# A change to a kernel

A Trainium2 kernel in raw Bass. Each change is traced through the code before it is run; then its result is given, and at the end why.

## The inputs

From the reference program:

~~~python
D_MODEL = 2048
BATCH = 1
SEQ = 512
DEPTH = 1
D_MIX = D_MODEL
W_POOL = D_MIX // 4
W_CONV = D_MIX // 4
W_DSA = D_MIX // 4
W_NSA = D_MIX - W_POOL - W_CONV - W_DSA
HEAD_DIM = 128
POOL_WINDOWS = (2, 4, 8, 16)
N_POOL_GROUPS = len(POOL_WINDOWS)
POOL_GROUP = W_POOL // N_POOL_GROUPS
CONV_WIDTH = 31
DSA_HEADS = W_DSA // HEAD_DIM
IDX_HEADS = 8
IDX_DIM = 64
DSA_TOPK_MAX = 256
NSA_HEADS = W_NSA // HEAD_DIM
NSA_CMP_BLOCK = 32
NSA_CMP_STRIDE = 16
NSA_SEL_BLOCK = 64
NSA_SEL_TOPK = 16
NSA_WINDOW = 512
Q_BLOCK = 128
D_FF = ((8 * D_MODEL + 3 * 256 - 1) // (3 * 256)) * 256
DN_ALPHA = (2 * DEPTH) ** 0.25
DN_BETA = (8 * DEPTH) ** -0.25
ATTN_SCALE = HEAD_DIM ** -0.5
IDX_SCALE = (IDX_HEADS * IDX_DIM) ** -0.5
IN_SIZES = (
    W_POOL,
    W_CONV, W_CONV,
    W_DSA, HEAD_DIM, HEAD_DIM,
    IDX_HEADS * IDX_DIM, IDX_DIM, IDX_HEADS,
    W_NSA,
    HEAD_DIM, HEAD_DIM,
    HEAD_DIM, HEAD_DIM,
    HEAD_DIM, HEAD_DIM,
    NSA_HEADS * 3,
)
def setup_inputs(seed: int = 0) -> dict:
    key = jax.random.key(seed)
    ks = jax.random.split(key, 24)
    L = DEPTH
    def nrm(k, shape, scale):
        return jax.random.normal(k, shape, jnp.float32) * scale
    return {
        'x': nrm(ks[0], (BATCH, SEQ, D_MODEL), 1.0),
        'w_in': nrm(ks[1], (L, D_MODEL, D_IN), D_MODEL ** -0.5),
        'w_out': nrm(ks[2], (L, D_MIX, D_MODEL), D_MIX ** -0.5 * DN_BETA),
        'pool_w': nrm(ks[3], (L, N_POOL_GROUPS, POOL_GROUP, POOL_GROUP), POOL_GROUP ** -0.5),
        'pool_scale': 1.0 + nrm(ks[4], (L, W_POOL), 0.1),
        'conv_w': nrm(ks[5], (L, CONV_WIDTH, W_CONV), CONV_WIDTH ** -0.5),
        'conv_b': nrm(ks[6], (L, W_CONV), 0.02),
        'conv_ln_g': 1.0 + nrm(ks[7], (L, W_CONV), 0.05),
        'conv_ln_b': nrm(ks[8], (L, W_CONV), 0.02),
        'conv_pw_w': nrm(ks[9], (L, W_CONV, W_CONV), W_CONV ** -0.5),
        'conv_pw_b': nrm(ks[10], (L, W_CONV), 0.02),
        'cmp_pos_k': nrm(ks[11], (L, NSA_CMP_BLOCK, HEAD_DIM), 0.1),
        'cmp_pos_v': nrm(ks[12], (L, NSA_CMP_BLOCK, HEAD_DIM), 0.1),
        'cmp_k_w1': nrm(ks[13], (L, NSA_CMP_BLOCK * HEAD_DIM, HEAD_DIM), (NSA_CMP_BLOCK * HEAD_DIM) ** -0.5),
        'cmp_k_w2': nrm(ks[14], (L, HEAD_DIM, HEAD_DIM), HEAD_DIM ** -0.5),
        'cmp_v_w1': nrm(ks[15], (L, NSA_CMP_BLOCK * HEAD_DIM, HEAD_DIM), (NSA_CMP_BLOCK * HEAD_DIM) ** -0.5),
        'cmp_v_w2': nrm(ks[16], (L, HEAD_DIM, HEAD_DIM), HEAD_DIM ** -0.5),
        'ln1_g': 1.0 + nrm(ks[17], (L, D_MODEL), 0.05),
        'ln1_b': nrm(ks[18], (L, D_MODEL), 0.02),
        'ln2_g': 1.0 + nrm(ks[19], (L, D_MODEL), 0.05),
        'ln2_b': nrm(ks[20], (L, D_MODEL), 0.02),
        'w_gate_up': nrm(ks[21], (L, D_MODEL, 2 * D_FF), D_MODEL ** -0.5),
        'w_down': nrm(ks[22], (L, D_FF, D_MODEL), D_FF ** -0.5 * DN_BETA),
    }
def setup_inputs(seed=0):
    import zlib
    import numpy as np
    out = dict(_drawn_inputs(seed))
    spreads = {}
    factors = {'conv_b': 8.0,
     'conv_ln_g': 6.256,
     'conv_ln_b': 24.303,
     'conv_pw_b': 8.0,
     'cmp_pos_k': 8.0,
     'cmp_pos_v': 7.445,
     'cmp_k_w1': 4.116,
     'cmp_k_w2': 4.119,
     'ln1_b': 2.731,
     'ln2_b': 2.875,
     'pool_scale': 3.813}
    for name, (base, spread) in spreads.items():
        noise = np.random.default_rng([zlib.crc32(name.encode()), seed]).standard_normal(out[name].shape)
        drawn = base * np.exp(spread * noise) if base else spread * noise
        out[name] = jnp.asarray(drawn.astype(out[name].dtype))
    for name, factor in factors.items():
        out[name] = (out[name] * factor).astype(out[name].dtype)
    return out
~~~

## The kernel

This version passes the check below. Parts that the changes do not touch are left out, as marked.

~~~python
from collections import namedtuple
from contextlib import ExitStack
import numpy as np
import concourse.bass as bass
from concourse import mybir
F32 = mybir.dt.float32
F32R = mybir.dt.float32r
ALU = mybir.AluOpType
ACT = mybir.ActivationFunctionType
AX = mybir.AxisListType
P = 128
SEQ = 512
D_MODEL = 2048
KT = D_MODEL // P
TT = SEQ // P
D_FF = 5632
HEADS = 4
# ... lines 18 to 20 left out
CMP_BLOCK, CMP_STRIDE = 32, 16
N_CMP = (SEQ - CMP_BLOCK) // CMP_STRIDE + 1
ALPHA = 2.0 ** 0.25
LN_EPS = 1e-5
ATTN_SCALE = float(P) ** -0.5
IDX_SCALE = float(IDX_HEADS * IDX_DIM) ** -0.5
SLOPES_DSA = [2.0 ** -(2 * h + 1) for h in range(HEADS)]
SLOPES_NSA = [2.0 ** -(2 * h + 2) for h in range(HEADS)]
MASKED = -1e30
PICKED = -3e38
SLAB = 2048
C_POOL, C_A, C_G, C_DQ, C_IQ, C_IK, C_NQ, C_NG = 0, 512, 1024, 1536, 2304, 2816, 2888, 4168
W_IKW, W_NG = IDX_DIM + IDX_HEADS, 3 * HEADS
N_IDX, N_IKWG, N_CONV, N_POOL, N_QKV = 0, 4, 5, 13, 17
N_IN = 33
N_OUT = 16
FF_CHUNKS = D_FF // P
FF_GROUPS = FF_CHUNKS // 4
S_IQ, S_IKWG, S_CONV, S_SPARE, S_POOL, S_DQ, S_DK, S_DV, S_NQ = 0, 4, 5, 9, 10, 14, 18, 19, 20
S_CK, S_CV, S_SK, S_SV, S_WK, S_WV = 24, 25, 26, 27, 28, 29
N_SLOTS = 30
CONV_OUT = [S_SPARE, S_CONV, S_CONV + 1, S_CONV + 2]
CONV_BANKS = [2, 3, 4, 5]
VEC_ROWS = CONV_WIDTH + 5
V_CB, V_LG, V_LB, V_PB, V_PS = range(CONV_WIDTH, VEC_ROWS)
UNITS = [(S_DQ + h, S_DK, S_DV, SLOPES_DSA[h]) for h in range(HEADS)]
for _h in range(HEADS):
    UNITS += [(S_NQ + _h, S_SK, S_SV, SLOPES_NSA[_h]), (S_NQ + _h, S_WK, S_WV, SLOPES_NSA[_h])]
N_UNITS = len(UNITS)
N_TILES = N_UNITS * TT
SLAB_OF = {S_POOL + g: N_POOL + g for g in range(4)}
SLAB_OF.update({S_DQ + s: N_QKV + s for s in range(16)})
T_SLOTS = [S_IQ, S_IQ + 1, S_IQ + 2, S_IQ + 3, S_IKWG, S_CONV + 3, S_CONV, S_CONV + 1]
RING = len(T_SLOTS)
EARLY = 6
TURN_LAG = EARLY
WEIGH_LAG = TURN_LAG + 2
OUT_LAG = WEIGH_LAG + 1
LO_LAG = OUT_LAG + 1
X1_BANKS = [0, 1, 2, 3, 4, 5, 0, 1, 2, 3, 6, 7, 0, 1, 2, 3]
SEL_OFF = [None, 0, 2 * P, 5 * P]
# ... lines 62 to 67 stand in the diff
PER_GROUP = 36
S_ORDER = ("s1", "s2", "s4", "s3")
TAIL_SLOTS = ((0, 22), (2, 22), (4, 83), (5, 83), (1, 22), (3, 22), (0, 23), (2, 23))
Chunk = namedtuple("Chunk", "m q at k1 k2 par h col")
def chunk_of(g, c, ahead=0):
    return Chunk(g * 4 + (c + 4 * ahead), g * PER_GROUP + (CHUNK_AT[c] + PER_GROUP * ahead), CHUNK_AT[c],
                 g * 32 + (16 * (1 + c // 2) + 32 * ahead), g * 128 + (16 * (1, 2, 3, 8)[c] + 128 * ahead), c % 2,
                 (c + 2) % 4, g * (4 * P) + (c + 2 + 4 * ahead) * P)
def head_of(u):
    return u if u < HEADS else HEADS + (u - HEADS) // 2
def closes_head(u):
    return u < HEADS or (u - HEADS) % 2 == 1
def build(nc, x, w_in, w_out, pool_w, pool_scale, conv_w, conv_b, conv_ln_g, conv_ln_b, conv_pw_w,
          conv_pw_b, cmp_pos_k, cmp_pos_v, cmp_k_w1, cmp_k_w2, cmp_v_w1, cmp_v_w2, ln1_g, ln1_b,
          ln2_g, ln2_b, w_gate_up, w_down, out):
    with ExitStack() as ctx:
        def sb(name, shape, dt=F32, where=ctx):
            return where.enter_context(nc.sbuf_tensor(name, shape, dt))
# ... lines 86 to 103 stand in the diff
                return sb(name, shape, F32, mixing)
            proj = sbm("proj", [P, N_SLOTS, SEQ])
            dist = sbm("dist", [P, SEQ])
            sel = sbm("sel", [P, 9 * P])
            pt = sbm("pt", [P, 2, 13 * P])
            blk = sbm("blk", [P, 2, CMP_BLOCK * CMP_BLOCK])
            cmp_p = sbm("cmp_p", [P, 16 * N_CMP])
            vecs = sbm("vecs", [P, 4, VEC_ROWS])
            pos = sbm("pos", [P, 2 * CMP_BLOCK])
            iwg = sbm("iwg", [P, TT, W_IKW + W_NG])
            cmp_dist = sbm("cmp_dist", [P, TT * N_CMP])
            cmp_kT = sbm("cmp_kT", [P, N_CMP])
            cmp_h = sbm("cmp_h", [P, 2, N_CMP])
            cmp_v = sbm("cmp_v", [N_CMP, P])
            w2 = sbm("w2", [P, 2, P])
            inv_count = sbm("inv_count", [P, 16])
            top8 = sbm("top8", [P, 8])
            row_max = sbm("row_max", [P, RING])
            neg_max = sbm("neg_max", [P, RING])
            row_sum = sbm("row_sum", [P, RING])
            row_inv = sbm("row_inv", [P, RING])
            cmp_m = sbm("cmp_m", [P, 16])
            cmp_r = sbm("cmp_r", [P, 16])
        feed = ExitStack()
        feed_ctx = ctx.enter_context(feed)
        acc = sb("acc", [P, TT, D_MODEL], F32, feed)
# ... lines 130 to 135 stand in the diff
            ln1_bias = sb("ln1_bias", [P, D_MODEL], F32, first_norm)
        s4_scope = ExitStack()
        with s4_scope:
# ... lines 139 to 153 stand in the diff
        pos_nat = sel[0:2 * CMP_BLOCK, SEQ:SEQ + P]
        later = cmp_p[:, 0:P]
        ones = cmp_p[:, P:2 * P]
        ik_high = blk[64:128, 0, 0:SEQ]
        relu_ring = pt[:, :, :].rearrange("p a b -> p (a b)")[:, 0:6 * SEQ].rearrange("p (r s) -> p r s", r=6)
        squares = relu_ring
        rstd_conv = proj[:, S_CONV + 3, :]
# ... lines 161 to 178 stand in the diff
        s_hi = {"s1": xs_1[:, :, 0, :], "s2": xs_2[:, :, 0, :], "s4": xs_4[:, :, 0, :],
                "s3": act_hi[:, 0:kh, HALF_TOKS:SEQ]}
        s_lo_part = {"s1": xs_1[:, :, 1, :], "s2": xs_2[:, :, 1, :], "s4": xs_4[:, :, 1, :],
                     "s3": act_lo[:, 0:kh, HALF_TOKS:SEQ]}
        s_source = {"s1": s_nat, "s2": s2_nat, "s4": s_nat, "s3": s_nat}
        p1_temp = [temps[:, i, :] for i in range(2)]
        p5_temp, p6_temp, p67_temp = (temps[:, i, :] for i in (2, 3, 4))
        silu_g = temps[:, 1:3, :].rearrange("p a n -> p (a n)")
        hid = temps[:, 3:5, :].rearrange("p a n -> p (a n)")
        r1 = [psum[:, 4 + i, 0:HALF_TOKS] for i in range(2)]
        r2, r3 = psum[:, 6, 0:HALF_TOKS], psum[:, 7, 0:HALF_TOKS]
        pt_flat = pt[:, :, :].rearrange("p a b -> p (a b)")
        aux_weights = {"v0": proj[:, S_IQ:S_IQ + 4, :].rearrange("p k s -> p (k s)"), "v1": raw[:, 1, :],
                       "pool": pt_flat[:, 0:SEQ], "pw": pt_flat[:, SEQ:SEQ + SLAB]}
        raw_loaded = [sem(f"raw_loaded{i}") for i in range(2)]
        aux_loaded = {name: sem(f"aux_loaded_{name}") for name in aux_weights}
        aux_used = sem("aux_used")
        split_begun = sem("split_begun")
        hi_done = sem("hi_done")
        split_done = sem("split_done")
        slab_done = sem("slab_done")
        x_loaded = [sem(f"x_loaded{i}") for i in range(TT)]
        small_loaded = sem("small_loaded")
        const_ready = sem("const_ready")
        ident_ready = sem("ident_ready")
        xt_done = sem("xt_done")
        xt_hi = sem("xt_hi")
        xt_lo = sem("xt_lo")
        bank_free = [sem(f"bank_free{i}") for i in range(2)]
        vec_t = sem("vec_t")
        vec_ready = sem("vec_ready")
        iwg_t = sem("iwg_t")
        iwg_ready = sem("iwg_ready")
        gates_ready = sem("gates_ready")
        ik_dup = sem("ik_dup")
        logit_done = sem("logit_done")
        relu_done = sem("relu_done")
        relu_used = sem("relu_used")
        dve = sem("dve")
        conv_out = sem("conv_out")
# ... lines 219 to 280 left out
        hi_ready = sem("hi_ready")
# ... lines 282 to 308 left out
        N_AUX = 2
        FF0 = N_IN + N_OUT
# ... lines 311 to 313 left out
        def tile_ready(eng, group, slab, i):
            if i < TT - 1:
                eng.wait_ge(tile_done, group * (TT - 1) + (i + 1))
            else:
                eng.wait_ge(slab_done, slab + 1)
        block = ctx.enter_context(nc.Block())
        @block.sync
        def _(sp):
            def load(slot, src, shape_k):
                dst = raw[:, slot, 0:shape_k * (SLAB // shape_k)].rearrange("p (k n) -> p k n", k=shape_k)
                nc.sync.dma_start(dst, src).then_inc(raw_loaded[slot], 16)
# ... lines 325 to 328 left out
            for h in range(2):
                dst = raw[:, 0, h * (SLAB // 2):(h + 1) * (SLAB // 2)].rearrange("p (k n) -> p k n", n=P)
                nc.sync.dma_start(dst, win[:, h * (KT // 2):(h + 1) * (KT // 2), C_IQ:C_IQ + P])\
# ... lines 332 to 334 left out
            load(1, win[:, :, C_IQ + P:C_IQ + 2 * P], KT)
            rows = ((conv_w[0], 0, CONV_WIDTH), (conv_b, V_CB, 1), (conv_ln_g, V_LG, 1),
                    (conv_ln_b, V_LB, 1), (conv_pw_b, V_PB, 1), (pool_scale, V_PS, 1))
            for src, at, n in rows:
                nc.sync.dma_start(sel[at:at + n, 0:SEQ], src).then_inc(small_loaded, 16)
# ... lines 340 to 343 left out
            for n in (2, 3):
                sp.wait_ge(split_done, n - 1)
                load(n % 2, win[:, :, C_IQ + n * P:C_IQ + (n + 1) * P], KT)
            sp.wait_ge(split_done, N_IKWG - 1)
            ikwg = raw[:, 0, 0:KT * (W_IKW + W_NG)].rearrange("p (k n) -> p k n", k=KT)
            nc.sync.dma_start(ikwg[:, :, 0:W_IKW], win[:, :, C_IK:C_IK + W_IKW]).then_inc(raw_loaded[0], 16)
            nc.sync.dma_start(ikwg[:, :, W_IKW:], win[:, :, C_NG:C_NG + W_NG]).then_inc(raw_loaded[0], 16)
            with sp.Fori(0, 4) as c:
                sp.wait_ge(split_done, 2 * c + (N_CONV - 1))
                load(1, win[:, :, bass.ds(c * P + C_G, P)], KT)
                sp.wait_ge(split_done, 2 * c + N_CONV)
                load(0, win[:, :, bass.ds(c * P + C_A, P)], KT)
            def pairs(count, first, column):
                with sp.Fori(0, count) as c:
                    sp.wait_ge(split_done, 2 * c + (first - 1))
                    load(1, win[:, :, bass.ds(c * (2 * P) + column, P)], KT)
                    sp.wait_ge(split_done, 2 * c + first)
                    load(0, win[:, :, bass.ds(c * (2 * P) + (column + P), P)], KT)
# ... lines 362 to 365 left out
            def aux_load(name, src, k):
                dst = aux_weights[name].rearrange("p (k n) -> p k n", k=k)
                nc.sync.dma_start(dst, src).then_inc(aux_loaded[name], 16)
# ... lines 369 to 392 left out
            def gate_up(first, chunk):
                for u in range(2):
                    sp.wait_ge(split_done, first + (u - 1))
                    load((u + 1) % 2, wgu[:, :, bass.ds(chunk * P + u * D_FF, P)], KT)
            gate_up(FF0, 0)
            sp.wait_ge(split_done, FF0 + 2)
            gate_up(FF0 + 2, 1)
            def block_load(slot, k_half, column):
                dst = raw_slot[slot].rearrange("p (k n) -> p k n", n=P)
                nc.sync.dma_start(dst, wgu[:, k_half * kh:(k_half + 1) * kh, column]).then_inc(block_loaded[slot], 16)
# ... lines 403 to 410 left out
            def load_down(slot, group, d):
                dst = raw_slot[slot].rearrange("p (k n) -> p k n", n=SEQ)
                n, half = d // 2, d % 2
                nc.sync.dma_start(dst, wdown[:, bass.ds(group * 4 + 2 * half, 2), n * SEQ:(n + 1) * SEQ])\
# ... lines 415 to 421 left out
            sp.wait_ge(split_done, FF0 + 3)
            load_b11(2 * P, 0)
            load_b11(3 * P, 1)
            sp.wait_ge(split_done, FF0 + 4)
# ... lines 426 to 504 left out
        def _(pool):
# ... lines 506 to 509 left out
            def split(slot, loads, n, words=SLAB, dst=None, used=-1):
                hi, lo = dst or (w_hi[:, slot, 0:words], w_lo[:, slot, 0:words])
                pool.wait_ge(raw_loaded[slot], loads)
                if used == -1 and not (isinstance(n, int) and n < 2):
                    used = n - 1
                if not (isinstance(used, int) and used <= 0):
                    pool.wait_ge(slab_done, used)
                nc.gpsimd.sem_inc(split_begun, 1)
                nc.gpsimd.tensor_scalar(hi, raw[:, slot, 0:words], 1.0, 1.0, ALU.mult, ALU.mult)\
                    .then_inc(hi_done, 1)
                pool.wait_ge(hi_done, n + 1)
                nc.gpsimd.tensor_tensor(lo, raw[:, slot, 0:words], hi.bitcast(F32), ALU.subtract)\
                    .then_inc(split_done, 1)
            for h in range(2):
                cols = slice(h * (SLAB // 2), (h + 1) * (SLAB // 2))
                pool.wait_ge(half_loaded[h], 16)
                nc.gpsimd.tensor_scalar(w_hi[:, 0, cols], raw[:, 0, cols], 1.0, 1.0, ALU.mult, ALU.mult)\
                    .then_inc(half_hi, 1)
                pool.wait_ge(half_hi, h + 1)
                nc.gpsimd.tensor_tensor(w_lo[:, 0, cols], raw[:, 0, cols], w_hi[:, 0, cols].bitcast(F32),
# ... lines 530 to 546 left out
            nc.gpsimd.memset(eps[:, :], LN_EPS).then_inc(const_ready, 1)
# ... lines 548 to 552 left out
            split(1, 16, 1)
            split(0, 16, 2)
            split(1, 32, 3)
            split(0, 48, N_IKWG, KT * (W_IKW + W_NG))
            with pool.Fori(0, (N_IN - N_CONV) // 2) as c:
                split(1, c * 16 + 48, 2 * c + N_CONV)
                split(0, c * 16 + 64, 2 * c + (N_CONV + 1))
            odd = 16 * (N_IN // 2 + N_AUX // 2)
            even = 16 * (N_IN // 2 + 1 + N_AUX // 2)
            def normalise(g):
                u, i = g // TT, g % TT
                p = proj[:, T_SLOTS[g % RING], 0:(i + 1) * P]
                inv = row_inv[:, g % RING:g % RING + 1]
                pool.wait_ge(inv_ready, g + 1)
                if u < HEADS:
                    ins = nc.gpsimd.tensor_scalar(p, p, inv, 1.0, ALU.mult, ALU.mult)
                else:
                    col = W_IKW + 3 * ((u - HEADS) // 2) + 1 + (u - HEADS) % 2
                    ins = nc.gpsimd.tensor_scalar(p, p, inv, iwg[:, i, col:col + 1], ALU.mult, ALU.mult)
                ins.then_inc(prob_ready, 1)
            def split_piece(m, c):
                slot, cols = (m + 1) % 2, slice(c * SLAB // 4, (c + 1) * SLAB // 4)
                n_piece = 4 * m + c + 1
                if c == 0:
                    pool.wait_ge(raw_loaded[slot], (even, odd)[slot] + 16)
                    pool.wait_ge(slab_done, N_IN)
                nc.gpsimd.tensor_scalar(w_hi[:, slot, cols], raw[:, slot, cols], 1.0, 1.0,
                                        ALU.mult, ALU.mult).then_inc(piece_hi, 1)
                pool.wait_ge(piece_hi, n_piece)
                nc.gpsimd.tensor_tensor(w_lo[:, slot, cols], raw[:, slot, cols],
                                        w_hi[:, slot, cols].bitcast(F32), ALU.subtract).then_inc(piece_lo, 1)
                if c == 3:
                    pool.wait_ge(piece_lo, n_piece)
                    nc.gpsimd.sem_inc(hi_done, 1)
                    nc.gpsimd.sem_inc(split_done, 1)
            pool.wait_ge(gates_ready, 1)
            for g in range(N_TILES):
                normalise(g)
                piece = g // TT - 2
                if g % TT == 0 and 0 <= piece < 8:
                    split_piece(piece // 4, piece % 4)
            def split_pairs(first, end):
                with pool.Fori(first, end) as c:
                    split(1, c * 16 + (odd + 16), 2 * c + N_IN)
                    split(0, c * 16 + (even + 16), 2 * c + (N_IN + 1))
            ff_pair = N_OUT // 2
            split_pairs(1, ff_pair - 1)
            split(1, odd + 16 * ff_pair, FF0 - 2)
# ... lines 601 to 608 stand in the diff
                nc.gpsimd.tensor_tensor(late[piece][1], raw_slot[TAIL_SLOTS[4 + piece][0]],
                                        late[piece][0].bitcast(F32), ALU.subtract).then_inc(late_low, 1)
        @block.tensor
        def _(pe):
            def passes(out_ap, stat_hi, stat_lo, mov_hi, mov_lo, first, last):
                nc.tensor.matmul(out_ap, stat_hi, mov_hi, start=first, stop=False)
                nc.tensor.matmul(out_ap, stat_hi, mov_lo, start=False, stop=False)
                return nc.tensor.matmul(out_ap, stat_lo, mov_hi, start=False, stop=last)
            pe.wait_ge(ident_ready, 1)
            def turn_x(i):
                pe.wait_ge(x_loaded[i], 16)
                for q in range(4):
                    g = 4 * i + q
                    if g >= 6:
                        pe.wait_ge(xt_lo, g - 5)
                    for k in range(4):
                        mm = nc.tensor.transpose(psum[:, 2 + g % 6, k * P:(k + 1) * P],
                                                 x_nat[:, i, (4 * q + k) * P:(4 * q + k + 1) * P], ident[:, :])
                    mm.then_inc(xt_done, 1)
            def feature_slab(bank, slot, ready, m=P):
                pe.wait_ge(split_done, ready)
                for k in range(KT):
                    cols = slice(k * m, (k + 1) * m)
                    mm = passes(psum[0:m, bank, :], w_hi[:, slot, cols], w_lo[:, slot, cols],
                                act_hi[:, k, :], act_lo[:, k, :], k == 0, k == KT - 1)
                return mm
            def proj_slab(n, m=P, free=None):
                parity = n % 2 if isinstance(n, int) else None
                if free is not None:
                    pe.wait_ge(bank_free[parity], free)
                feature_slab(parity, parity, n + 1, m).then_inc(slab_done, 1)
            def proj_pairs(first, count):
                with pe.Fori(0, count) as c:
                    for b in (1, 0):
                        pe.wait_ge(bank_free[b], c + ((first - 1) // 2 + (1 - b)))
                        feature_slab(b, b, 2 * c + (first + 2 - b)).then_inc(slab_done, 1)
            half_toks = SEQ // 2
            turn_x(0)
            turn_x(1)
            for half in range(2):
                pe.wait_ge(xt_lo, 8 * half + 8)
                toks = slice(half * half_toks, (half + 1) * half_toks)
                for k in range(KT):
                    if half == 0 and k % (KT // 2) == 0:
                        pe.wait_ge(half_lo, k // (KT // 2) + 1)
                    cols = slice(k * P, (k + 1) * P)
                    mm = passes(psum[:, 0, toks], w_hi[:, 0, cols], w_lo[:, 0, cols],
                                act_hi[:, k, toks], act_lo[:, k, toks], k == 0, k == KT - 1)
                    if half == 0 and k in (KT // 2 - 1, 3 * KT // 4 - 1):
                        turn_x(2 if k < KT // 2 else 3)
            mm.then_inc(slab_done, 1)
# ... lines 660 to 677 left out
            for e in range(3 * IDX_HEADS):
# ... lines 679 to 681 left out
                half = slice(64 * (h % 2), 64 * (h % 2) + 64)
                keys = proj[0:64, S_IKWG, 0:(i + 1) * P] if h % 2 == 0 else ik_high[:, 0:(i + 1) * P]
                nc.tensor.matmul(psum[:, 2 + e % 4, 0:(i + 1) * P], proj[half, S_IQ + h // 2, i * P:(i + 1) * P],
# ... lines 685 to 717 left out
            def mix_product(m):
# ... lines 719 to 726 left out
                for c in range(4):
                    at = c * SEQ + (chunk - 4) * P
                    mm = nc.tensor.matmul(psum[:, bank, :], aux_weights["pw"][:, at:at + P], proj[:, CONV_OUT[c], :],
# ... lines 730 to 801 left out
            def ring(slab):
                return w_hi[:, slab % 2, :], w_lo[:, slab % 2, :]
            def out_tile(n, part, i, slab):
                toks, out_ap = slice(i * P, (i + 1) * P), psum[:, 4 * (n % 2) + i, :]
                w_h, w_l = slab
                for k in range(4):
                    t, cols = 4 * part + k, slice(k * SEQ, (k + 1) * SEQ)
                    first_mm, last_mm = t == 0, t == KT - 1
# ... lines 810 to 813 left out
            for g in range(TURN_LAG, N_TILES + WEIGH_LAG):
                i = g - (N_TILES + WEIGH_LAG - TT)
                if i >= 0:
# ... lines 817 to 822 left out
                    if i == TT - 1:
                        mm.then_inc(slab_done, 1)
# ... lines 825 to 841 left out
            for n in range(3):
                for part in range(1 if n == 0 else 0, 4):
# ... lines 844 to 847 left out
                    for i in range(TT):
# ... lines 849 to 851 left out
                        if i == TT - 1:
                            mm.then_inc(slab_done, 1)
                        elif part == 3:
                            mm.then_inc(tile_done, 1)
            for part in range(2):
# ... lines 857 to 862 left out
                mm.then_inc(slab_done, 1)
            def turn_x1(i):
                pe.wait_ge(x1_ready[i], 1)
                for q in range(4):
                    e = 4 * i + q
                    if e >= 6:
                        pe.wait_ge(x1_lo, e - 5)
                    elif e >= 4:
                        pe.wait_ge(tile_added, TILES0 + 12 + (e - 4) + 1)
                    for k in range(4):
                        mm = nc.tensor.transpose(psum[:, X1_BANKS[e], k * P:(k + 1) * P],
                                                 acc[:, i, (4 * q + k) * P:(4 * q + k + 1) * P], ident[:, :])
                    mm.then_inc(x1_t, 1)
            pe.wait_ge(split_done, FF0 - 1)
            for i in range(TT):
                if i == TT - 1:
                    turn_x1(0)
                for part, slab in ((2, ring(FF0 - 2)), (3, spare_slot)):
                    if part == 3:
                        pe.wait_ge(split_done, FF0)
                        if i == TT - 1:
                            turn_x1(1)
                    mm = out_tile(3, part, i, slab)
                    if i == TT - 1:
                        mm.then_inc(slab_done, 1)
                    elif part == 3:
                        mm.then_inc(tile_done, 1)
            def turn_s(e):
                source = s_source[S_ORDER[e]]
                for t in range(2):
                    pe.wait_ge(s_natural, 2 * e + t + 1)
                    for q in range(2):
                        b = 2 * t + q
                        if e > 0:
                            pe.wait_ge(s_low, 4 * (e - 1) + b + 1)
                        for k in range(4):
                            mm = nc.tensor.transpose(psum[:, b, k * P:(k + 1) * P],
                                                     source[:, t, (4 * q + k) * P:(4 * q + k + 1) * P], ident[:, :])
                        mm.then_inc(s_t, 1)
            for half in range(2):
# ... lines 903 to 909 stand in the diff
                        mm = passes(psum[:, 4 + u, toks], w_hi[:, 1 - u, cols], w_lo[:, 1 - u, cols],
                                    act_hi[:, k, toks], act_lo[:, k, toks], k == 0, k == KT - 1)
                        if half == 0 and v == 1 and k in (KT // 2 - 1, 3 * KT // 4 - 1):
                            turn_x1(2 if k < KT // 2 else 3)
                        if half == 1 and v == 1 and k == KT // 2 - 1:
                            turn_s(0)
                    if half == 1:
                        mm.then_inc(slab_done, 1)
            for u in range(2):
# ... lines 919 to 925 stand in the diff
                mm.then_inc(slab_done, 1)
            pe.wait_ge(hid_ready, 1)
            nc.tensor.sem_inc(c11_done, 2)
            early, after = slice(0, HALF_TOKS), slice(HALF_TOKS, SEQ)
            def product(ch, e, out_ap, mov_hi, mov_lo, opens):
                pe.wait_ge(lo_ready, ch.q + e + 1)
                stat_hi, stat_lo = ring_hi(ch.at + e), ring_lo(ch.at + e)
                for k in range(kh):
                    cols = slice(k * P, (k + 1) * P)
                    nc.tensor.matmul(out_ap, stat_hi[:, cols], mov_hi[:, k, :], start=opens and k == 0, stop=False,
                                     skip_group_check=not opens)
                    nc.tensor.matmul(out_ap, stat_hi[:, cols], mov_lo[:, k, :], start=False, stop=False,
                                     skip_group_check=not opens)
                    mm = nc.tensor.matmul(out_ap, stat_lo[:, cols], mov_hi[:, k, :], start=False, stop=k == kh - 1,
                                          skip_group_check=not opens)
                mm.then_inc(gran_done, 1)
            def chunk(ch, first=False):
                pe.wait_ge(c11_done, ch.m + 1)
                product(ch, 0, r1[ch.par], act_hi[:, 0:kh, early], act_lo[:, 0:kh, early], True)
                pe.wait_ge(c12_done, ch.m + 1)
                if first:
                    pe.wait_ge(s_low, 4)
                product(ch, 1, r3, s_hi["s1"], s_lo_part["s1"], True)
                pe.wait_ge(c21_done, ch.m + 1)
                if first:
                    pe.wait_ge(s_low, 8)
                product(ch, 2, r2, s_hi["s2"], s_lo_part["s2"], True)
                pe.wait_ge(p5_copied, ch.m + 1)
                if first:
                    pe.wait_ge(s_low, 12)
                product(ch, 3, r3, s_hi["s4"], s_lo_part["s4"], False)
                pe.wait_ge(p6_copied, ch.m + 1)
                if first:
                    pe.wait_ge(s_low, 16)
                product(ch, 4, r2, s_hi["s3"], s_lo_part["s3"], False)
                pe.wait_ge(p1_copied, ch.m + 1)
                product(ch, 5, r1[ch.par], act_hi[:, kh:KT, early], act_lo[:, kh:KT, early], False)
                pe.wait_ge(p67_copied, ch.m + 1)
                product(ch, 6, r2, act_hi[:, kh:KT, after], act_lo[:, kh:KT, after], False)
            def down_products(i, k, stat, w_h, w_l, col):
# ... lines 966 to 969 left out
            def down(g, pieces, ahead=0):
                for d in pieces:
                    n, half = d // 2, d % 2
# ... lines 973 to 975 left out
                    for i in range(TT):
                        if half == 0:
                            pe.wait_ge(tile_added, g * 16 + (4 * n + TILES0 + 12 + i + 1 + 16 * ahead))
                        for k in (2 * half, 2 * half + 1):
# ... lines 980 to 982 left out
                        elif half == 1:
# ... lines 984 to 1001 left out
            for e in range(16):
# ... lines 1003 to 1011 left out
                for k in range(4):
# ... lines 1013 to 1021 left out
                    w_h, w_l = late[piece - 4] if piece >= 4 else (ring_hi(first_at + piece), ring_lo(first_at + piece))
# ... lines 1023 to 1025 left out
        def _(act):
# ... lines 1027 to 1032 left out
            def copy_out(n, slot, scale=1.0, rows=P):
                act.wait_ge(slab_done, n + 1)
                nc.scalar.activation(proj[0:rows, slot, :], psum[0:rows, n % 2, :], ACT.Copy,
                                     scale=scale).then_inc(bank_free[n % 2], 1)
            def conv_gate(c):
                n = N_CONV + 2 * c
                act.wait_ge(slab_done, n + 1)
# ... lines 1040 to 1075 left out
            nc.scalar.activation(rstd_conv, psum[:, 3, :], ACT.Sqrt, bias=eps[:, :]).then_inc(std_ready, 1)
# ... lines 1077 to 1123 left out
                cols = slice(h * TT * N_CMP, (h + 1) * TT * N_CMP)
                nc.scalar.activation(cmp_p[:, cols], cmp_p[:, cols], ACT.Exp, scale=SLOPES_NSA[h])\
                    .then_inc(cmp_exp, 1)
            def turned(g):
                u, i = g // TT, g % TT
                act.wait_ge(tr_done, g + 1)
                if i == 0 and u >= 2:
                    act.wait_ge(pv_done, u - 1)
                dst = pt[:, u % 2, :].rearrange("p (b s) -> p b s", s=P)[:, i:i + 3 * i + 1:3, :]
                nc.scalar.copy(dst, psum[:, 4 + g % 2, 0:(i + 1) * P].rearrange("p (b s) -> p b s", s=P))\
                    .then_inc(pt_ready, 1)
            def head_out(u):
                if closes_head(u):
                    o = head_of(u)
                    act.wait_ge(pv_done, u + 1)
                    nc.scalar.copy(act_hi[:, MIX_ORDER[8 + o], :], psum[:, 6 + o % 2, :]).then_inc(mix_hi, 1)
            for g in range(TURN_LAG, N_TILES + OUT_LAG):
                if TURN_LAG <= g < N_TILES + TURN_LAG:
                    turned(g - TURN_LAG)
                if EARLY <= g < N_TILES:
                    exponentials(g)
                if g >= OUT_LAG and (g - OUT_LAG) % TT == TT - 1:
                    head_out((g - OUT_LAG) // TT)
            def deviation(i, half):
                act.wait_ge(var_ready, TT * half + i + 1)
                nc.scalar.activation(std[:, i:i + 1], moments[:, i, 1:2], ACT.Sqrt, bias=eps[:, :])\
                    .then_inc(std_done, 1)
            def x1_high(i):
                for q in range(4):
                    e = 4 * i + q
                    act.wait_ge(x1_t, e + 1)
                    nc.scalar.copy(act_hi[:, 4 * q:4 * q + 4, i * P:(i + 1) * P],
                                   psum[:, X1_BANKS[e], :].rearrange("p (k s) -> p k s", k=4)).then_inc(x1_hi, 1)
            deviation(0, 0)
            deviation(1, 0)
            x1_high(0)
            x1_high(1)
            deviation(2, 0)
            deviation(3, 0)
# ... lines 1163 to 1169 stand in the diff
            def s_high_parts(e):
                for b in range(4):
                    t, q = b // 2, b % 2
                    act.wait_ge(s_t, 4 * e + b + 1)
                    nc.scalar.copy(s_hi[S_ORDER[e]][:, 4 * q:4 * q + 4, t * P:(t + 1) * P],
                                   psum[:, b, :].rearrange("p (k s) -> p k s", k=4)).then_inc(s_high, 1)
            def residual(i):
                nc.scalar.mul(acc[:, i, :], acc[:, i, :], ALPHA).then_inc(scaled, 1)
            def high(at, src):
                nc.scalar.copy(ring_hi(at), src).then_inc(hi_ready, 1)
            def chunk_high(ch, e):
                if e == 0:
                    act.wait_ge(block_loaded[2 + ch.par], ch.k1)
                elif e in (1, 2):
                    act.wait_ge(t_ready, ch.m * 4 + e)
                elif e == 3:
                    act.wait_ge(block_loaded[4], ch.k2)
                elif e == 4:
                    act.wait_ge(t_ready, ch.m * 4 + 3)
                elif e == 5:
                    act.wait_ge(block_loaded[5], ch.k2)
                else:
                    act.wait_ge(t_ready, ch.m * 4 + 4)
                high(ch.at + e, raw_slot[(2 + ch.par, 2 + ch.par, 2 + ch.par, 4, ch.par, 5, 2 + ch.par)[e]])
            def down_high(g, d):
                act.wait_ge(block_loaded[4 + d % 2], g * 128 + 16 * (4 + d // 2))
                high(DOWN_AT + d, raw_slot[4 + d % 2])
            def tail_high(d):
                slot, loads = TAIL_SLOTS[d]
                act.wait_ge(block_loaded[slot], 16 * loads)
                if d < 4:
                    high(CHUNK_AT[1] + 7 + d, raw_slot[slot])
                else:
                    nc.scalar.copy(late[d - 4][0], raw_slot[slot]).then_inc(hi_ready, 1)
            def tail_pair(d):
                tail_high(d)
                tail_high(4 + d)
            def early_high(h, ready):
                act.wait_ge(h1_ready, ready)
                nc.scalar.copy(h_part(h, 0)[:, 0:HALF_TOKS], p6_temp).then_inc(hid_hi, 1)
            def after_high(h, ready):
                act.wait_ge(h2_ready, ready)
                nc.scalar.copy(h_part(h, 0)[:, HALF_TOKS:SEQ], p67_temp).then_inc(hid_hi, 1)
# ... lines 1213 to 1267 left out
            act.wait_ge(slab_done, FF0 + 4)
# ... lines 1269 to 1271 left out
            nc.scalar.copy(h_part(1, 0)[:, 0:HALF_TOKS], p6_temp).then_inc(hid_hi, 1)
# ... lines 1273 to 1288 left out
        def _(ve):
# ... lines 1290 to 1308 left out
            def conv_value(c):
                n = N_CONV + 2 * c + 1
                copied(ve, n - 1)
                ve.wait_ge(slab_done, n + 1)
# ... lines 1313 to 1367 left out
            for g in range(4):
# ... lines 1369 to 1373 left out
                for s in range(g + 1):
                    step, dst = 2 ** s, bufs[s % 2]
                    nc.vector.tensor_copy(dst[:, 0:step], src[:, 0:step])
                    link(nc.vector.tensor_tensor(dst[:, step:], src[:, step:], src[:, 0:SEQ - step], ALU.add))
                    src = dst
# ... lines 1379 to 1402 left out
            for kv, slot in enumerate((S_CK, S_CV)):
                copied(ve, SLAB_OF[slot])
                src = proj[:, slot, :].rearrange("p (c b) -> p b c", b=CMP_STRIDE)
                dst = blk[:, kv, :].rearrange("p (l c) -> p l c", c=CMP_BLOCK)
                for a in range(2):
                    rows = slice(CMP_STRIDE * a, CMP_STRIDE * (a + 1))
                    at = pos[:, kv * CMP_BLOCK + CMP_STRIDE * a:kv * CMP_BLOCK + CMP_STRIDE * (a + 1)]
                    nc.vector.tensor_tensor(dst[:, rows, 0:N_CMP], src[:, :, a:a + N_CMP],
                                            at.unsqueeze(2).to_broadcast([P, CMP_STRIDE, N_CMP]),
# ... lines 1412 to 1474 left out
            flat = cmp_p[:, :].rearrange("p (h e) -> p h e", h=HEADS)
            rows = cmp_p[:, :].rearrange("p (e c) -> p e c", c=N_CMP)
            ve.wait_ge(cmp_logit, 1)
            link(nc.vector.tensor_tensor(flat, psum[:, 0, 0:16 * N_CMP].rearrange("p (h e) -> p h e", h=HEADS),
# ... lines 1479 to 1534 left out
            def rstd_of(i, half):
                ve.wait_ge(std_done, TT * half + i + 1)
                link(nc.vector.reciprocal(rstd[:, i:i + 1], std[:, i:i + 1]))
# ... lines 1538 to 1540 left out
            def centre(i, cols, count, half):
                ve.wait_ge(var_ready, count)
                y = acc[:, i, cols]
                link(nc.vector.scalar_tensor_tensor(out=y, in0=y, scalar=moments[:, i, 0:1],
                                                    in1=gains[half][:, cols], op0=ALU.subtract, op1=ALU.mult))
            def scale_and_shift(i, cols, count, done, half):
                ve.wait_ge(rstd_ready, count)
                y = acc[:, i, cols]
                nc.vector.scalar_tensor_tensor(out=y, in0=y, scalar=rstd[:, i:i + 1], in1=biases[half][:, cols],
# ... lines 1550 to 1586 left out
            def first_half(i):
                return acc[:, i, 0:GRAN]
            def second_half(i):
                return acc[:, i, GRAN:D_MODEL]
# ... lines 1591 to 1601 left out
            def chunk_low(ch, e):
                b11, b12, b22, b21 = raw_slot[2 + ch.par], raw_slot[ch.par], raw_slot[4], raw_slot[5]
                low(ch.q + e, ring_hi(ch.at + e), ring_lo(ch.at + e), (b11, b11, b11, b22, b12, b21, b11)[e])
# ... lines 1605 to 1622 left out
            def early_low(h, count):
                ve.wait_ge(hid_hi, count)
                nc.vector.tensor_tensor(h_part(h, 1)[:, 0:HALF_TOKS], p6_temp,
                                        h_part(h, 0)[:, 0:HALF_TOKS].bitcast(F32), ALU.subtract).then_inc(hid_lo, 1)
            def after_low(h, count):
                ve.wait_ge(hid_hi, count)
                nc.vector.tensor_tensor(h_part(h, 1)[:, HALF_TOKS:SEQ], p67_temp,
                                        h_part(h, 0)[:, HALF_TOKS:SEQ].bitcast(F32), ALU.subtract).then_inc(hid_lo, 1)
# ... lines 1631 to 1674 left out
            combine(0, s_nat, lambda t: first_half(2 + t), lambda t: second_half(2 + t), ALU.add)
            ve.wait_ge(s_natural, 2)
            combine(1, s2_nat, lambda t: s_nat[:, t, :], first_half, ALU.subtract)
# ... lines 1678 to 1680 left out
            combine(2, s_nat, second_half, lambda t: s2_nat[:, t, :], ALU.subtract)
            ve.wait_ge(slab_done, FF0 + 2)
# ... lines 1683 to 1688 left out
            combine(3, s_nat, first_half, lambda t: first_half(2 + t), ALU.subtract)
# ... lines 1690 to 1693 left out
            ve.wait_ge(slab_done, FF0 + 4)
# ... lines 1695 to 1717 left out
            for e in range(16):
# ... lines 1719 to 1722 left out
                if n == 3:
                    moments_of(i)
                    width = SEQ if i == TT - 1 else D_MODEL
                    for at in range(0, D_MODEL, width):
                        cols = slice(at, at + width)
                        centre(i, cols, TT + i + 1, 1)
                        if at == 0:
# ... lines 1730 to 1747 left out
~~~

## The check

Each version is built for the chip and then run in the instruction-level simulator with its race detector on. The run must end, and the outputs must be finite and agree with the reference within bounds. A version can fail by a data race, a semaphore race, a deadlock, NaN or inf, wrong values, a read of memory that it has not written, or a refusal by the build. The simulator fills memory that was never written with NaN and refuses most reads of bytes that still belong to an earlier tile.

## Change 1, to the kernel above

~~~diff
--- before.py
+++ after.py
@@ -62,6 +62,7 @@
 MIX_ORDER = [0, 1, 4, 5, 6, 7, 2, 3] + list(range(8, 16))
 MIX_BANKS = [4, 5, 6, 7, 4, 5, 6, 7]
 GRAN = SLAB // 2
+SHIFT = 8
 HALF_TOKS = SEQ // 2
 CHUNK_AT = (0, 7, 14, 29)
 DOWN_AT = 21
@@ -86,18 +87,19 @@
         def sem(name):
             return ctx.enter_context(nc.semaphore(name))
         psum = ctx.enter_context(nc.psum_tensor("psum", [P, 8, SEQ], F32))
+        eps = sb("eps", [P, 1])
+        std = sb("std", [P, TT])
+        w_room = sb("w_room", [P, 4 * SLAB + P + SHIFT], F32R)
+        w_hi, w_lo = (w_room[:, SHIFT + at:SHIFT + at + 2 * SLAB].rearrange("p (s n) -> p s n", s=2)
+                      for at in (0, 2 * SLAB + P))
         act = sb("act", [P, 2, KT, SEQ], F32R)
         act_hi, act_lo = act[:, 0, :, :], act[:, 1, :, :]
-        w_hi = sb("w_hi", [P, 2, SLAB], F32R)
-        w_lo = sb("w_lo", [P, 2, SLAB], F32R)
         raw = sb("raw", [P, 2, SLAB])
         stats = sb("stats", [P, TT, 4, 6])
         moments = sb("moments", [P, TT, 2])
         rstd = sb("rstd", [P, TT])
         shift = sb("shift", [P, TT])
-        std = sb("std", [P, TT])
         ident = sb("ident", [P, P])
-        eps = sb("eps", [P, 1])
         mixing = ExitStack()
         with mixing:
             def sbm(name, shape):
@@ -130,6 +132,17 @@
         raw_c = sb("raw_c", [P, 2, GRAN], F32, feed)
         temps = sb("temps", [P, 5, HALF_TOKS], F32, feed)
         h01 = sb("h01", [P, 2, 2, SEQ], F32R, feed)
+        s_scope = ExitStack()
+        with s_scope:
+            s_nat = sb("s_nat", [P, 2, GRAN], F32, s_scope)
+        h23 = sb("h23", [P, 2, 2, SEQ], F32R, feed)
+        s2_scope = ExitStack()
+        with s2_scope:
+            below_s2 = sb("below_s2", [P, 2 * SLAB + SHIFT], F32, s2_scope)
+            s2_nat = sb("s2_nat", [P, 2, GRAN], F32, s2_scope)
+        x_room = sb("x_room", [P, 4 * SLAB + SHIFT], F32R, feed)
+        xs_1, xs_2 = (x_room[:, SHIFT + at:SHIFT + at + 2 * SLAB].rearrange("p (k a n) -> p k a n", a=2, n=HALF_TOKS)
+                      for at in (0, 2 * SLAB))
         first_norm = ExitStack()
         with first_norm:
             ln1_gain = sb("ln1_gain", [P, D_MODEL], F32, first_norm)
@@ -139,15 +152,6 @@
             xs_4 = sb("xs_4", [P, KT // 2, 2, HALF_TOKS], F32R, s4_scope)
         ln2_gain = sb("ln2_gain", [P, D_MODEL], F32, feed)
         ln2_bias = sb("ln2_bias", [P, D_MODEL], F32, feed)
-        xs_1 = sb("xs_1", [P, KT // 2, 2, HALF_TOKS], F32R, feed)
-        s2_scope = ExitStack()
-        with s2_scope:
-            s2_nat = sb("s2_nat", [P, 2, GRAN], F32, s2_scope)
-        xs_2 = sb("xs_2", [P, KT // 2, 2, HALF_TOKS], F32R, feed)
-        s_scope = ExitStack()
-        with s_scope:
-            s_nat = sb("s_nat", [P, 2, GRAN], F32, s_scope)
-        h23 = sb("h23", [P, 2, 2, SEQ], F32R, feed)
         gains, biases = (ln1_gain, ln2_gain), (ln1_bias, ln2_bias)
         x_nat = proj[:, 0:16, :].rearrange("p (i k) s -> p i (k s)", i=TT)
         vec_nat = sel[0:VEC_ROWS, 0:SEQ]
@@ -161,18 +165,16 @@
         tmp_a, tmp_b = blk[:, 0, 0:SEQ], blk[:, 0, SEQ:2 * SEQ]
         cmp_pre = proj[0:N_CMP, S_IKWG, 0:2 * P]
         cmp_pT = blk[0:N_CMP, :, :].rearrange("c a b -> c (a b)").rearrange("c (h s) -> c h s", h=HEADS)
-        flat_1, flat_2 = (t[:, :, :, :].rearrange("p k a n -> p (k a n)") for t in (xs_1, xs_2))
-        spare_slot = (flat_1[:, 0:SLAB], flat_1[:, SLAB:2 * SLAB])
-        late = [(flat[:, at:at + GRAN], flat[:, at + GRAN:at + 2 * GRAN])
-                for flat in (flat_1, flat_2) for at in (0, 2 * GRAN)]
+        spare_slot = (x_room[:, SHIFT:SHIFT + SLAB], x_room[:, SHIFT + SLAB:SHIFT + 2 * SLAB])
+        late = [(x_room[:, at:at + GRAN], x_room[:, at + GRAN:at + 2 * GRAN]) for at in range(0, 8 * GRAN, 2 * GRAN)]
         raw_slot = [raw[:, i // 2, (i % 2) * GRAN:(i % 2 + 1) * GRAN] for i in range(4)] + \
             [raw_c[:, i, :] for i in range(2)]
         def ring_hi(at):
-            r = (at + 2) % 4
-            return w_hi[:, r // 2, (r % 2) * GRAN:(r % 2 + 1) * GRAN]
+            r = at % 4
+            return w_room[:, r * GRAN:r * GRAN + GRAN]
         def ring_lo(at):
-            r = (at + 2) % 4
-            return w_lo[:, r // 2, (r % 2) * GRAN:(r % 2 + 1) * GRAN]
+            r = at % 4
+            return w_room[:, P + (4 + r) * GRAN:P + (4 + r) * GRAN + GRAN]
         def h_part(j, part):
             return (h01, h23)[j // 2][:, part, j % 2, :]
         kh = KT // 2
@@ -601,8 +603,8 @@
             split(0, even + 16 * ff_pair, FF0 - 1, dst=spare_slot, used=0)
             split(0, even + 16 * (ff_pair + 1), FF0, used=FF0 - 2)
             split(1, odd + 16 * (ff_pair + 1), FF0 + 1, used=FF0)
-            split(1, odd + 16 * (ff_pair + 2), FF0 + 2)
-            split(0, even + 16 * (ff_pair + 2), FF0 + 3)
+            split(1, odd + 16 * (ff_pair + 2), FF0 + 2, dst=(w_hi[:, 0, :], w_lo[:, 0, :]))
+            split(0, even + 16 * (ff_pair + 2), FF0 + 3, dst=(w_hi[:, 1, :], w_lo[:, 1, :]))
             first_tail = (FF_GROUPS - 1) * PER_GROUP + CHUNK_AT[1] + 7
             for piece in range(4):
                 pool.wait_ge(hi_ready, first_tail + 2 * piece + 2)
@@ -903,7 +905,7 @@
                 pe.wait_ge(x1_lo, 8 * half + 8)
                 toks = slice(half * half_toks, (half + 1) * half_toks)
                 for v in range(2):
-                    u = 1 - v if half == 0 else v
+                    u = 1 - v
                     pe.wait_ge(split_done, FF0 + 1 + v)
                     for k in range(KT):
                         cols = slice(k * P, (k + 1) * P)
@@ -919,7 +921,7 @@
                 pe.wait_ge(split_done, FF0 + 3 + u)
                 for k in range(KT):
                     cols = slice(k * P, (k + 1) * P)
-                    mm = passes(psum[:, 6 + u, :], w_hi[:, 1 - u, cols], w_lo[:, 1 - u, cols],
+                    mm = passes(psum[:, 6 + u, :], w_hi[:, u, cols], w_lo[:, u, cols],
                                 act_hi[:, k, :], act_lo[:, k, :], k == 0, k == KT - 1)
                     if (u, k) in ((0, 1), (0, 12), (1, 3)):
                         turn_s({(0, 1): 1, (0, 12): 2, (1, 3): 3}[u, k])
@@ -1163,7 +1165,7 @@
             x1_high(2)
             x1_high(3)
             def gate(j):
-                act.wait_ge(slab_done, FF0 + 2 * j + 1)
+                act.wait_ge(slab_done, FF0 + 2 + j)
                 if j == 1:
                     act.wait_ge(hid_ready, 1)
                 nc.scalar.activation(silu_g, psum[:, 4 + 2 * j, :], ACT.Silu).then_inc(silu_done, 1)
~~~

### Trace

1. The hunks in order.
   - `SHIFT = 8`: a new constant.
   - `w_hi` and `w_lo` become views of one `w_room`. `eps` and `std` are declared earlier.
   - `s_nat`, `h23`, `s2_nat` and `x_room` (holding `xs_1` and `xs_2`) now stand before `ln1_gain`. `below_s2` is padding.
   - The old declarations of `xs_1`, `s2_nat`, `xs_2`, `s_nat` and `h23` are removed.
   - `spare_slot`, `late`, `ring_hi` and `ring_lo` are re-addressed.
   - Pool: the splits FF0+2 and FF0+3 get a `dst` in the other slot.
   - PE: `u = 1 - v` in both halves, and the second pair reads slot `u`.
   - ACT: `gate(j)` waits for FF0+2+j.

2. Extents of `w_room` in words (size 4·2048+128+8 = 8328).
   - `w_hi` slot 0 is [8,2056) and slot 1 is [2056,4104). `w_lo` starts at 8+4096+128 = 4232: slot 0 is [4232,6280), slot 1 is [6280,8328). The last word is exactly the end.
   - `ring_hi` r=0..3 gives [0,1024), [1024,2048), [2048,3072), [3072,4096). `ring_lo` gives [4224,5248), [5248,6272), [6272,7296), [7296,8320).
   - Does ring piece 0 of lo touch `w_hi` slot 1? 4224 is above 4104, so the P gap keeps them apart. Pieces 0 and 1 meet slot 0 only; pieces 2 and 3 meet slot 1, and piece 2 also meets the last 8 words of slot 0.

3. Which weights sit in which slot? `gate_up(FF0, 0)` loads gate into raw 1 and up into raw 0. The split of FF0 goes to slot 0 (up), FF0+1 to slot 1 (gate).
   - PE half 0: v=0 gives u=1, slot 0, with `split_done` FF0+1; v=1 gives u=0, slot 1, with FF0+2.
   - Half 1 now repeats that order: up into bank 5 with slot 0, `slab_done` = FF0+1 = 50; then gate into bank 4 with slot 1, `slab_done` = 51. The operands match the banks.

4. Does the split FF0+2 overwrite live weights? With `used == -1` and integer n it waits `slab_done` ≥ n−1 = 50. At 50 PE has finished slot 0 for the last time, while slot 1 is still read. The destination is slot 0, ending at 2056, where slot 1 begins. FF0+3 waits 51 and writes slot 1, whose last reads raised 51.
   - Sources stay raw 1 (gate of chunk 1), then raw 0 (up). PE for u=0 waits `split_done` FF0+3 and reads slot 0, gate, into bank 6; u=1 waits FF0+4 and reads slot 1, up, into bank 7. Data and waits agree.
   - Raw is unchanged: `load_b11` still follows `split_done` FF0+3, when raw 1 has been read.

5. `gate(0)` reads bank 4. Under the new order bank 4 is final only at `slab_done` 51, and the wait is FF0+2 = 51. `gate(1)` waits 52, unchanged from FF0+3, and bank 6 is final there. PE does not write bank 4 again until `product`, which follows `hid_ready`.
   - VectorE reaches its FF0+2 wait after `combine(2)`, so bank 5 is also final.
   - Accumulation: `start` at half 1 clears has-written bits of the bank but not its data, by the Trainium skill's PSUM page. Half 0 of bank 5 and of bank 4 are each complete by then, so their columns survive.

6. Can the later wait of `gate(0)` make a cycle? Between 50 and 51 PE runs one product and `turn_s(0)`. That waits `s_natural` 1 and 2, and for e=0 has no `s_low` wait. `combine(0, ...)` on VectorE makes those from `acc`. `x1_lo` ≥ 16 was already required earlier in half 1, so every `x1_high` is past. `turn_s(1)`, which needs ACT through `s_low`, comes only after 51. No printed wait closes a cycle.

7. Ring against the weight slots at the hand-over. Before, at=0,1 mapped onto slot 1 halves, read by u=0; now they map inside slot 0, also read by u=0. Pieces 2 and 3 were in the slot read by u=1 and still are. The 8-word overlap of piece 2 with slot 0 concerns reads that ended earlier still. So any guard valid for the old pieces is valid for the new ones. The first calls of `high` are left out. Writers and readers use the same `ring_hi`/`ring_lo`, with r = `at % 4` on all sides.

8. Upper region, in words from the base of `proj`. `acc` 8192, `raw_c` 2048, `temps` 1280 and `h01` 2048 end at 13568.
   - New: `s_nat`/`h23` [13568,15616); `x_room` [15616,23816); `ln1_*`, then `xs_4`, then `ln2_*` in [23816,27912). `s2_nat` starts at `x_room` word 4104, the start of `xs_2`, the same relation as before. `s_nat` equals `h23` in size and place, as before.
   - `spare_slot` is now [15624,19720): the end of `dist`, all of `sel`, and much of `pt` (17024 on). Its split passes `used=0`. Is that ordered after attention? Pool has just run the split of FF0−2, which waits `slab_done` 46, while slab 36's count, the last slab of the first output columns, follows the last attention unit's `mix_hi`. Readers of `dist`, `sel` and `pt` all feed that result. Closed by that wait.

9. `ln1_gain` now covers the end of `cmp_v`'s neighbours: `w2`, `inv_count`, `top8`, `row_max` to `row_inv`, `cmp_m` and `cmp_r` (to about 24129). The DMA's wait is left out. The old `ln1_gain` lay on [13568,15616), which holds slots 28 and 29, `S_WK` and `S_WV`, read by PE in the very last unit. A guard that covers the last `S_WV` read also covers `normalise(47)` reading `row_inv`, since `prob_ready` leads to that product. The old `ln1_bias` likewise lay on `pt`. The new placement is no more demanding.

10. `late` starts at word 0 of `x_room` while `xs_1` is [8,4104) and `xs_2` [4104,8200). late[0] and late[1] cover [0,4096), inside or below `xs_1`. late[2] high is [4096,5120) and so also hits the last 8 words of `xs_1`, low part, k=7. Is that ordered?
    - PE reads it in `product(ch, 1, ...)`, before `xs_2` in product 2. `gran_done` rises only once per product, so a guard for late[2] on `xs_2` implies product 1 is over; PE matmuls complete in program order by the skill's TensorE page. ACT also writes late[0] and late[1] high, on `xs_1`, earlier.
    - late[1] low ends at 4096, so no piece reaches `xs_2` early. Closed.

11. Space, in words. `eps`+`std` 5, `w_room` 8328, `act` 16384, `raw` 4096, `stats` 96, `moments` 8, `rstd` 4, `shift` 4, `ident` 128: 29053. Plus 27912 gives 56965 words = 227860 bytes, with small padding beside the tiny tensors. The old total is 28917+27904 = 56821 words = 227284 bytes. The skill gives 224 KiB = 229376 active, leaving at most 1516 bytes. The 16 KiB scratch reserve cannot apply here, since 227284 already builds.
    - Views: each `rearrange` count matches (2·2048; 8·2·256 = 4096), offsets are 32 bytes and whole elements, and dim 0 stays the partitions. `x_room[0:8]` is first written by late[0] high before its read.

12. Weighing. Slot reversal, bank order, gate wait and dst changes form one consistent set. The riskiest new access is Pool's split of FF0+2 into slot 0 during PE's last slot 1 product; it is closed by `slab_done` ≥ FF0+1 together with the new `u = 1 - v`. Next is late[2] high over the tail of `xs_1`, closed by product order. The remaining doubt is in left-out waits and the thin space margin. The forecast is that the version passes.

Verdict before the run: it passes the check (chance of passing: 84 in 100).

### Result

The version passed the check. It also gave the right result on a Trainium2 chip.

## Why change 1 passed

A near version failed with a data race:

~~~text
RaceCondition: Single-core race (core 0)
WRITE(w_room) without proper synchronization with prior op READ(w_room) which is Pool instruction #184, but this WRITE is only synchronized with Pool instructions through #182.
Prior Instruction I-802 :  PL TensorTensor wait:S[hi_done]>=53 out=[dt.float32r@w_room_set+4104:[[8200, 128], [1, 2048]]] in=[dt.float32@raw_set:[[4096, 128], [1, 2048]], dt.float32@w_room_set+8:[[8200, 128], [1, 2048]]] op=AluOpType.subtract  update:S[split_done]++1
Current Instruction I-6528 : ACT TensorCopy wait:S[block_loaded2]>=16 out=[dt.float32r@w_room_set+2048:[[8200, 128], [1, 1024]]] in=[dt.float32@raw_set+2048:[[4096, 128], [1, 1024]]]  update:S[hi_ready]++1
~~~

From that version to this one:

~~~diff
--- before.py
+++ after.py
@@ -90,7 +90,7 @@
         eps = sb("eps", [P, 1])
         std = sb("std", [P, TT])
-        w_room = sb("w_room", [P, 4 * SLAB + SHIFT], F32R)
+        w_room = sb("w_room", [P, 4 * SLAB + P + SHIFT], F32R)
         w_hi, w_lo = (w_room[:, SHIFT + at:SHIFT + at + 2 * SLAB].rearrange("p (s n) -> p s n", s=2)
-                      for at in (0, 2 * SLAB))
+                      for at in (0, 2 * SLAB + P))
         act = sb("act", [P, 2, KT, SEQ], F32R)
         act_hi, act_lo = act[:, 0, :, :], act[:, 1, :, :]
@@ -171,9 +171,9 @@
             [raw_c[:, i, :] for i in range(2)]
         def ring_hi(at):
-            r = (at + 2) % 4
+            r = at % 4
             return w_room[:, r * GRAN:r * GRAN + GRAN]
         def ring_lo(at):
-            r = (at + 2) % 4
-            return w_room[:, (4 + r) * GRAN:(4 + r) * GRAN + GRAN]
+            r = at % 4
+            return w_room[:, P + (4 + r) * GRAN:P + (4 + r) * GRAN + GRAN]
         def h_part(j, part):
             return (h01, h23)[j // 2][:, part, j % 2, :]
@@ -604,6 +604,6 @@
             split(0, even + 16 * (ff_pair + 1), FF0, used=FF0 - 2)
             split(1, odd + 16 * (ff_pair + 1), FF0 + 1, used=FF0)
-            split(1, odd + 16 * (ff_pair + 2), FF0 + 2)
-            split(0, even + 16 * (ff_pair + 2), FF0 + 3)
+            split(1, odd + 16 * (ff_pair + 2), FF0 + 2, dst=(w_hi[:, 0, :], w_lo[:, 0, :]))
+            split(0, even + 16 * (ff_pair + 2), FF0 + 3, dst=(w_hi[:, 1, :], w_lo[:, 1, :]))
             first_tail = (FF_GROUPS - 1) * PER_GROUP + CHUNK_AT[1] + 7
             for piece in range(4):
@@ -906,5 +906,5 @@
                 toks = slice(half * half_toks, (half + 1) * half_toks)
                 for v in range(2):
-                    u = 1 - v if half == 0 else v
+                    u = 1 - v
                     pe.wait_ge(split_done, FF0 + 1 + v)
                     for k in range(KT):
@@ -922,5 +922,5 @@
                 for k in range(KT):
                     cols = slice(k * P, (k + 1) * P)
-                    mm = passes(psum[:, 6 + u, :], w_hi[:, 1 - u, cols], w_lo[:, 1 - u, cols],
+                    mm = passes(psum[:, 6 + u, :], w_hi[:, u, cols], w_lo[:, u, cols],
                                 act_hi[:, k, :], act_lo[:, k, :], k == 0, k == KT - 1)
                     if (u, k) in ((0, 1), (0, 12), (1, 3)):
@@ -1166,5 +1166,5 @@
             x1_high(3)
             def gate(j):
-                act.wait_ge(slab_done, FF0 + 2 * j + 1)
+                act.wait_ge(slab_done, FF0 + 2 + j)
                 if j == 1:
                     act.wait_ge(hid_ready, 1)
~~~

The weak spot is the first ring write by ACT. In the near version `ring_hi(0)` had r=2, so it wrote words [2048,3072) of `w_room`. `w_hi` slot 0 is [8,2056), so 8 words overlap.

The message shows this. The Pool subtract waits `hi_done` >= 53, which makes it the low part of split FF0+3 (n = 52). It reads `w_room` from 8 for 2048 words, while ACT writes from 2048 for 1024. ACT was synchronized only through Pool #182 and the reader is #184. ACT's order very likely came through `gate(1)`, whose `slab_done` wait of 52 covers only split FF0+2.

Now `r = at % 4` puts pieces 0 and 1 in [0,2048). That range touches only slot 0, which holds FF0+2 by the new `dst`, and PE reads `w_hi[:, u, cols]`. FF0+3 is in [2056,4104). The `P` gap starts low piece 0 at 4224; without it, that piece would start at 4096 and hit the last 8 words of high slot 1 (not run).

`u = 1 - v` finishes slot 0 at 50, the value split FF0+2 waits for. Bank 4 is then final at 51, which `FF0 + 2 + j` waits for.

The rule, from the message and code: a write needs order after every earlier read of any byte it covers. Before the change, `w_hi` and the ring shared exact slot boundaries, so piece 0 touched slot 1 alone.

The trace in hindsight. The forecast was right. Steps 2 and 7 decided it: the extents, the `P` gap, and pieces 0 and 1 moved into slot 0 with the FF0+2 data. Step 7 argues from PE's reads and does not name Pool's read of the high part, the access that raced in the near version. 

Steps 7, 8, 9 and 10 rest partly on left-out waits: the first ring writes, the last `mix_hi`, the `ln1_gain` load and the guard of `late`. The pass shows the detector found no race there in the run. Step 11's inference that the 16 KiB reserve does not bind, with at most 1516 bytes left under 229376, is settled by the build and the chip run.

To carry over. When two sets of views over one buffer are shifted against each other, list each piece's word range against every slot it touches, the few words at the ends included. For each overlap, check that the writer's wait covers the last reader on every engine, the engine that splits the data included.
